# A change to a kernel

A Trainium2 kernel in raw Bass. Each change is traced through the code before it is run; then its result is given, and at the end why.

## The inputs

From the reference program:

~~~python
D_MODEL = 1024
BATCH = 1
SEQ = 256
DEPTH = 2
HEAD_DIM = 64
POOL_WIDTH = D_MODEL // 4
POOL_WINDOWS = (2, 4, 8, 16)
N_POOL_GROUPS = len(POOL_WINDOWS)
POOL_GROUP_DIM = POOL_WIDTH // N_POOL_GROUPS
CONV_WIDTH = (3 * D_MODEL) // 8
CONV_KERNEL = 31
SGU_WIDTH = D_MODEL - POOL_WIDTH - CONV_WIDTH
SGU_HEADS = SGU_WIDTH // HEAD_DIM
CHUNK = 128
D_MIX = POOL_WIDTH + CONV_WIDTH + SGU_WIDTH
D_IN = POOL_WIDTH + 2 * CONV_WIDTH + 2 * SGU_WIDTH
D_FF = ((8 * D_MODEL // 3 + 127) // 128) * 128
N_EXPERTS = 8
TOP_K = 2
D_FF_EXPERT = 7 * D_MODEL // 2
N_MOD = 6
EPS = 1e-6
CTX_LEN = 256
GRID_W = 64
HG_WIDTH = D_MODEL // 2
HG_DIM = 128
HG_HEADS = HG_WIDTH // HG_DIM
CHUNK_2 = 64
DA_WIDTH = D_MODEL // 4
DA_HEADS = 4
DA_V = DA_WIDTH // DA_HEADS
DA_QK = DA_V // 2
DA_QK_WIDTH = DA_HEADS * 2 * DA_QK
Q_BLOCK = 128
ROPE_THETA = 10000.0
ROPE_AXIS_DIM = DA_QK // 2
FT_WIDTH = D_MODEL // 4
FT_GROUPS = 4
MIX_WIDTH = HG_WIDTH + DA_WIDTH + FT_WIDTH
def setup_inputs(seed=0):
    out = dict(first_inputs(seed))
    for name, value in second_inputs(seed + 1).items():
        if name != "x":
            out[name + "_2"] = value
    return out
def setup_inputs(seed=0):
    import zlib
    import numpy as np
    out = dict(_drawn_inputs(seed))
    spreads = {}
    factors = {'conv_b': 5.903,
     'conv_ln_b': 4.011,
     'router_b': 4.011,
     'norm_g_2': 3.037,
     'hg_lb_logits_2': 8.0,
     'hg_onorm_2': 8.0,
     'da_subln_2': 8.0}
    for name, (base, spread) in spreads.items():
        noise = np.random.default_rng([zlib.crc32(name.encode()), seed]).standard_normal(out[name].shape)
        drawn = base * np.exp(spread * noise) if base else spread * noise
        out[name] = __import__('jax').numpy.asarray(drawn.astype(out[name].dtype))
    for name, factor in factors.items():
        out[name] = (out[name] * factor).astype(out[name].dtype)
    return out
~~~

## The kernel

This version passes the check below. Parts that the changes do not touch are left out, as marked.

~~~python
import math
from contextlib import ExitStack
import numpy as np
import concourse.bass as bass
from concourse import mybir
ALU = mybir.AluOpType
ACT = mybir.ActivationFunctionType
F32 = mybir.dt.float32
U8 = mybir.dt.uint8
I32 = mybir.dt.int32
AX_X = mybir.AxisListType.X
P = 128
D = 1024
KC = D // P
SEQ = 256
TX = SEQ // P
POOL_W, CONV_W, SGU_W = 256, 384, 384
CC = CONV_W // P
TAPS = 31
PAD = TAPS // 2
# ... lines 21 to 26 left out
E_ = 8
FFE = 3584
EPS = 1e-6
SLOTS = 4
HG = 512
# ... lines 32 to 36 left out
ATT_SCALE = 32 ** -0.5
POOL_WINDOWS = (2, 4, 8, 16)
class Count:
    def __init__(self):
        self.n, self.k, self.per, self.it = {}, {}, {}, None
    def up(self, sem, by=1):
        s = id(sem)
        if self.it is None:
            self.n[s] = self.n.get(s, 0) + by
            return self.n[s]
        assert s in self.per, sem
        self.k[s] = self.k.get(s, 0) + by
        return self.it * self.per[s] + (self.n.get(s, 0) + self.k[s])
    def at(self, sem):
        s = id(sem)
        now = self.n.get(s, 0) + self.k.get(s, 0)
        return now if self.it is None else self.it * self.per[s] + now
    def begin(self, it, *per):
        self.it, self.per, self.k = it, {id(s): n for s, n in per}, {}
    def end(self, passes):
        for s, n in self.per.items():
            assert self.k.get(s, 0) == n, (self.k.get(s, 0), n)
# ... lines 59 to 67 stand in the diff
def cover_tiles(T):
    return [(0, t) for t in range(4)] if T == 4 else [(b, t) for t in range(2) for b in range(2)]
# ... lines 70 to 137 left out
def program(nc, a, out, stages):
    ctx = ExitStack()
    with ctx:
        def sb(name, shape, dt=F32):
            return ctx.enter_context(nc.sbuf_tensor("sb_" + name, shape, dt))
        def sem(name):
            return ctx.enter_context(nc.semaphore(name))
        ring = [sb(f"weights{j}", [P, KC, 512]) for j in range(SLOTS)]
        x = sb("x", [P, 4, D])
        hT = sb("hT", [P, KC, 512])
        mixT = sb("mixT", [P, KC, 512])
# ... lines 149 to 151 left out
        ones = sb("ones", [P, P])
# ... lines 153 to 156 left out
        cols = sb("cols", [P, 310])
        conv_cols = sb("conv_cols", [P, 2 * CC, TAPS])
# ... lines 159 to 161 left out
        rows = sb("mod_rows", [P, 512])
# ... lines 163 to 167 left out
        eps = sb("eps", [P, 1])
# ... lines 169 to 178 left out
        PARAMS = 9216
# ... lines 180 to 183 left out
        pool_bd = view(PARAMS + 5120, 4, P)
        sgu_ln = view(PARAMS + 5632, 4, SGU_W)
        glu = view(0, CC, SEQ + 2 * PAD)
        sig = view(860, CC, SEQ)
        conv_y = view(1628, CC, SEQ)
        conv_sq = view(2396, CC, SEQ)
        pool_tok = view(3164, TX, POOL_W)
        diffT = view(3676, 2, SEQ)
# ... lines 192 to 194 left out
        lnw = view(6492, 2, SEQ)
# ... lines 196 to 203 left out
        diag1 = view(7552, KC, P)
# ... lines 205 to 267 left out
        psum = ctx.enter_context(nc.psum_tensor("banks", [P, 8, 512], F32))
        landed = [sem(f"landed{j}") for j in range(7)]
        freed = [sem(f"freed{j}") for j in range(7)]
        cond_in = sem("cond_in")
        x_in = sem("x_in")
        consts_in = sem("consts_in")
# ... lines 274 to 278 left out
        rows_copied = sem("rows_copied")
        mods_turned = sem("mods_turned")
# ... lines 281 to 290 left out
        proj = sem("proj_ready")
        dve_link = sem("dve_link")
        act_link = sem("act_link")
        glu_sig = sem("glu_sig")
        glu_done = sem("glu_done")
        pool_in = sem("pool_in")
        sgu_turned = sem("sgu_turned")
        act_copied = sem("act_copied")
        v_normed = sem("v_normed")
        pool_diff = sem("pool_diff")
        diff_copied = sem("diff_copied")
        pool_out = sem("pool_out")
        sgu_mixed = sem("sgu_mixed")
        sgu_gated = sem("sgu_gated")
        conv_done = sem("conv_done")
# ... lines 306 to 310 left out
        mix_ready = sem("mix_ready")
        w_out_done = sem("w_out_done")
# ... lines 313 to 336 left out
        last_scattered = sem("last_scattered")
        stored = sem("stored")
# ... lines 339 to 344 stand in the diff
        gu_done_e = sem("expert_gu_done")
        silu_done_e = sem("expert_silu_done")
# ... lines 347 to 351 left out
        landed2 = [sem(f"second_landed{j}") for j in range(SLOTS)]
        freed2 = [sem(f"second_freed{j}") for j in range(SLOTS)]
        def landed_of(L):
            return landed if L < 2 else landed2
        def freed_of(L):
            return freed if L < 2 else freed2
        def cond_of(L, s):
            return 0 if L < 2 else 1 + s
        def mods_of_ffn(L):
            gu, down = GU_MODS.get(L, []), DOWN_MODS.get(L, [])
            return gu + [[]] * (11 - len(gu)), down + [[]] * (6 - len(down))
# ... lines 363 to 369 stand in the diff
            return psum[:, u % 2, 0:T * P], psum[:, u % 2, T * P:2 * T * P]
        def gain_cols(L, i):
            lo = 16 * i + KC * L if L < 2 else 32 + KC * (4 * (L - 2) + 2 * i)
            return cols[:, lo:lo + KC]
        def post_cols(L, i):
            lo = 32 + KC * (4 * (L - 2) + 2 * i + 1)
            return cols[:, lo:lo + KC]
        PACKS = [(96, 0), (22, 96), (96, 118), (96, 214)]
        SGU_BANK = (4, 5, 2)
        LOGIT, TOP, EQ1, CUM, SEL1, EQ2, SEL2, SEL, DIFF, EXPD, W1, W2, COMB, POS = range(14)
        loaded = {}
# ... lines 381 to 417 left out
        LAST = 3
# ... lines 419 to 425 stand in the diff
            return psum[:, d, :]
# ... lines 427 to 430 left out
        def fourier_step(L, n):
            return (n % 2, n // 2) if n < 2 * T_OUT[L] else None
        def start_x(L):
            return sum(2 * T_OUT[m] for m in stages if m < L) + (TX if L >= 2 else 0)
# ... lines 435 to 453 left out
        T_OUT = [2, 2, 4, 2]
        slot_k1024 = [w.rearrange("p k n -> p (k n)").rearrange("p (k n) -> p k n", n=D)
                      for w in [r[:, :, :] for r in ring] + moe_ring[SLOTS:]]
        slot_k2048 = [r[:, :, :].rearrange("p k n -> p (k n)").rearrange("p (k n) -> p k n", n=2048) for r in ring]
        slot_gu = [w.rearrange("p k (h n) -> p k h n", h=2) for w in slot_k1024]
        @block.sync
# ... lines 460 to 468 stand in the diff
            turn = [0, 0]
            def next_slot():
                g = int(L >= 2)
                turn[g] += 1
                return (turn[g] - 1) % SLOTS
            def plain(src):
                j, k = next_slot(), src.shape[1]
                h = (k + 1) // 2
                claim(j)
                for lo, hi in ((0, h), (h, k)):
                    sp.dma_start(ring[j][:, lo:hi, 0:src.shape[2]], src[:, lo:hi, :]).then_inc(landed_of(L)[j], 16)
                c.up(freed_of(L)[j])
            def mods(loads):
                for M, n in loads:
                    j, (g, r) = next_slot(), divmod(n, 4)
                    claim(j)
                    for kk in range(2):
                        sp.dma_start(slot_k2048[j][:, kk, :], ada[M][:, 2 * r + kk, g * 2048:(g + 1) * 2048])\
                            .then_inc(landed_of(L)[j], 16)
                    c.up(freed_of(L)[j])
            def ffn(gate, up, down):
                with_gu, with_down = mods_of_ffn(L)
                for b in range(11):
                    j = next_slot()
                    claim(j)
                    sp.dma_start(ring[j][:, :, 0:GU], gate[:, :, b * GU:(b + 1) * GU]).then_inc(landed_of(L)[j], 16)
                    sp.dma_start(ring[j][:, :, GU:512], up[:, :, b * GU:(b + 1) * GU]).then_inc(landed_of(L)[j], 16)
# ... lines 496 to 531 left out
            for n, name in enumerate(("c", "c_2", "c_ctx_2")):
                src = a[name] if len(a[name].shape) == 1 else a[name][0]
# ... lines 534 to 538 left out
            for row, n, src in ((0, 0, a["mix_norm_g"]), (16, 0, a["ffn_norm_g"]), (0, 1, a["pool_scale"]),
                                (4, 1, a["conv_b"]), (10, 1, a["conv_ln_g"]), (16, 1, a["conv_ln_b"]),
                                (0, 2, a["ada_b"]), (0, 3, a["b_mod_2"])):
                src = src.rearrange("l (k p) -> (l k) p", p=P)
                const(packs[row:row + src.shape[0], n, :], src, consts_in)
            const(packs[32:96, 0, :], a["norm_g_2"].rearrange("l n (k p) -> (l n k) p", p=P), consts_in)
            for l in range(2):
                const(conv_raw[0:TAPS, l * CONV_W:(l + 1) * CONV_W], a["conv_w"][l], consts_in)
            mods([(0, n) for n in range(2, 4)])
            def late_consts():
                const(band, a["k_band"].rearrange("(t p) g n -> p t (g n)", p=P))
                const(sgu_raw, a["sgu_w"].rearrange("l h p q -> p (l h) q"))
                const(sgu_bias[0:1, :], a["sgu_b"].rearrange("(o l) h p -> o (l h p)", o=1))
                for l in range(2):
                    for n, name in enumerate(("sgu_ln_g", "sgu_ln_b")):
                        const(sgu_ln[:, 2 * l + n, :], a[name][l:l + 1, :].to_broadcast((P, SGU_W)))
                sp.wait_ge(pool_cleared, 1)
                for l in range(2):
# ... lines 557 to 562 stand in the diff
                const(mask_words[:, :], a["k_masks"])
                const(x[:, 2:4, :], a["ctx_2"][0].rearrange("(t p) n -> p t n", p=P))
# ... lines 565 to 578 stand in the diff
                        if L == 2:
                            sp.wait_ge(freed[j], c.at(freed[j]) - 3 * E_ * (BATCHES - 1) + 1)
                        plain(w_in2[l][:, :, lo:lo + 512])
                    sp.wait_ge(x_ready, start_x(L))
                    for dst, src in ((dft_tok, a["k_dft_tok"].rearrange("(t p) n -> p t n", p=P)),
# ... lines 584 to 587 left out
                        sp.dma_start(dst, src).then_inc(params2_in, 16)
                    if l:
                        src = a["hg_lb_logits_2"].rearrange("(o d) l n -> o (d l n)", o=1).to_broadcast((P, 4 * HG))
                        sp.dma_start(bounds.rearrange("p d l n -> p (d l n)"), src).then_inc(params2_in, 16)
# ... lines 592 to 608 left out
                sp.dma_start(out[0, t * P:(t + 1) * P, :], x[:, t, :]).then_inc(stored, 16)
            sp.wait_ge(stored, 16 * TX)
# ... lines 611 to 617 stand in the diff
            owed = []
            def tag(ins):
                if owed:
                    ins.then_inc(owed.pop(0), 1)
                return ins
            def pay(bank):
                while owed:
                    tag(pe.matmul(psum[0:1, bank, 510:512], ones[:, 0:1], ones[:, 0:2], start=True, stop=True))
            def transpose(dst, src, n=P):
                return pe.transpose(dst, src, ident[0:n, 0:n])
            turns = [0, 0]
            def take(L):
                g = int(L >= 2)
                j = turns[g] % SLOTS
                turns[g] += 1
                pe.wait_ge(landed_of(L)[j], c.up(landed_of(L)[j], 32))
                return j
            def mods_load(L, r, bank):
                j = take(L)
                for kk in range(2):
                    for q in range(4):
                        k = 2 * r + kk
                        mm = pe.matmul(psum[32 * q:32 * q + 32, bank, :], cond[:, k, :],
                                       slot_k2048[j][:, kk, q * 512:(q + 1) * 512], start=(k == 0), stop=(k == KC - 1))
                        if (kk, q) != (1, 3):
                            tag(mm)
                if r == 3:
                    mm.then_inc(rows_ready, 1)
                else:
                    tag(mm)
                owed.append(freed_of(L)[j])
            def mods_turn(M, g, bank):
                pe.wait_ge(rows_copied, c.up(rows_copied))
                for q in range(4):
                    lo = turned_at(M, g) + 12 * q
                    ins = pe.matmul(psum[:, bank, lo:lo + 12], rows[:, q * P:(q + 1) * P], strip_sel[:, :],
                                    start=True, stop=True)
# ... lines 655 to 668 stand in the diff
                    mm = pe.matmul(psum[:, first_bank + h, :], ones[:, :],
                                   diag[:, 4 * h:4 * h + 4, :].rearrange("p k f -> p (k f)"),
# ... lines 671 to 674 left out
            def turn_tile(t, bank, src=None):
                pe.wait_ge(xn_ready, c.up(xn_ready))
                for k in range(KC):
                    tr = transpose(psum[:, bank + k // 4, (k % 4) * P:(k % 4 + 1) * P],
                                   (xn[:, t % 2, :] if src is None else src)[:, k * P:(k + 1) * P])
                    if k < KC - 1:
                        tag(tr)
                tr.then_inc(xn_turned, 1)
            def tile_in():
                pe.wait_ge(hT_act, c.up(hT_act))
                pe.wait_ge(hT_dve, c.up(hT_dve))
            def project_T(L, chunks, T, place, sem):
                j = take(L)
                for ch in range(chunks):
                    for k in range(KC):
                        mm = pe.matmul(place(ch), ring[j][:, k, ch * P:(ch + 1) * P], hT[:, k, 0:T * P],
                                       start=(k == 0), stop=(k == KC - 1))
                        if k < KC - 1:
# ... lines 693 to 703 stand in the diff
                    mm.then_inc(sem, 1)
                owed.append(freed_of(L)[j])
# ... lines 706 to 715 stand in the diff
                    tr = transpose(psum[:, 2 + h // 4, (h % 4) * P:(h % 4 + 1) * P], sgu_raw[:, L * SGU_HEADS + h, :])
# ... lines 717 to 733 stand in the diff
                    dst = psum[:, SGU_BANK[n // 2], (n % 2) * SEQ:(n % 2 + 1) * SEQ]
                    pe.matmul(dst, v_n[:, t, j * P:(j + 1) * P],
                              sgu_wT[:, 2 * j:2 * j + 2, :].rearrange("p h q -> p (h q)"), start=True, stop=False)
# ... lines 737 to 753 stand in the diff
                    for n in range(2):
                        for k in range(KC):
                            mm = pe.matmul(psum[:, out_bank(L, n, t), :], mixT[:, k, t * P:(t + 1) * P], ring[j[n]][:, k, :],
                                           start=(k == 0), stop=(k == KC - 1))
                            if k < KC - 1:
                                tag(mm)
                            if t and n and k == 3:
                                if t >= 2:
                                    tile_in()
                                turn_tile(t - 1, 4)
                        mm.then_inc(w_out_done, 1)
                        if t == T_OUT[L] - 1:
                            owed.append(freed_of(L)[j[n]])
                tile_in()
            def mixer2(L):
                W = T_OUT[L]
                units = [(t, h) for t in range(W) for h in range(HEADS)]
                tiles = [0]
# ... lines 772 to 777 left out
                def attend(u):
# ... lines 779 to 782 left out
                    for m in range(2):
                        r, ch = 32 * ((2 * h + m) % 4), (2 * h + m) // 4
# ... lines 785 to 810 left out
                def tile(j, t, turned=None):
                    dst = tile_bank()
# ... lines 813 to 821 left out
                    mm.then_inc(proj, 1)
                def fourier(half, n):
                    dst = tile_bank()
# ... lines 825 to 832 left out
                    mm.then_inc(proj, 1)
# ... lines 834 to 864 left out
                for h in range(HEADS):
                    dst = tile_bank()[:, 0:W * P]
# ... lines 867 to 871 left out
                    mm.then_inc(proj, 1)
# ... lines 873 to 907 left out
                def level(n, d, lv):
                    t = SCAN[n][d]
                    dst, k, q = level_bank(d, lv), k_dec[:, n % 2, d, :], q_dec[:, n % 2, d, :]
# ... lines 911 to 991 left out
            def ffn(L, T):
# ... lines 993 to 995 left out
                def ride(loads):
                    for M, n in loads:
                        mods_load(L, n % 4, 6)
                        if n % 4 == 3:
                            waiting.append((M, n // 4))
                def turn_waiting():
                    while waiting:
                        mods_turn(*waiting.pop(0), 7)
# ... lines 1004 to 1104 left out
            def route_positions():
# ... lines 1106 to 1111 left out
                pe.matmul(psum[:, 7, 2 * E_:3 * E_], ones[:, :], sel[1], start=False, stop=True).then_inc(positions, 1)
# ... lines 1113 to 1124 left out
            def scatter(done=scattered):
# ... lines 1126 to 1130 left out
                for t in range(TX):
                    for ab in range(2):
                        for n in range(2):
                            rows = slice(64 * n, 64 * n + 64)
# ... lines 1135 to 1228 left out
            pe.wait_ge(consts_in, CONSTS)
            for n, (height, lo) in enumerate(PACKS):
                tr = transpose(psum[:, 6, lo:lo + height], packs[0:height, n, :], height)
            for n in range(2 * CC):
                tr = transpose(psum[:, 7, n * TAPS:(n + 1) * TAPS], conv_raw[0:TAPS, n * P:(n + 1) * P], TAPS)
            tr.then_inc(packs_turned, 1)
            turn_tile(0, 4)
            turn_tile(1, 1)
            pe.wait_ge(ones_set, 1)
            mods_load(0, 2, 0)
            mods_load(0, 3, 0)
            mods_turn(0, 0, 3)
            tile_in()
            tile_in()
# ... lines 1243 to 1253 stand in the diff
                    tile_in()
                    route_logits(1)
# ... lines 1256 to 1262 left out
                    turn_tile(2, 4, ctx_n[:, 0, :])
                    scatter(last_scattered)
                    tile_in()
# ... lines 1266 to 1276 left out
        def _(act):
            c = Count()
            def link(ins, sem=None):
                sem = sem or act_link
                ins.then_inc(sem, 1)
                act.wait_ge(sem, c.up(sem))
            def copy_rows(bank):
                act.wait_ge(rows_ready, c.up(rows_ready))
                act.activation(rows[:, :], psum[:, bank, :], ACT.Copy).then_inc(rows_copied, 1)
# ... lines 1286 to 1296 left out
            def square(src, junk, at, done=ss_ready):
                act.activation(junk, src, ACT.Square, accum_out=st[:, at:at + 1]).then_inc(done, 1)
# ... lines 1299 to 1306 left out
            def y_square(done, t, n, bank):
# ... lines 1308 to 1312 left out
                else:
                    act.activation(st[:, YR + t:YR + t + 1], st[:, YS + 2 * t + 1:YS + 2 * t + 2], ACT.Sqrt, bias=first,
                                   scale=1.0 / D).then_inc(root_ready, 1)
# ... lines 1316 to 1322 left out
            def out_norm(L):
                for t in range(T_OUT[L]):
                    if L >= 2:
                        y_square(w_out_done, t, 0, out_bank(L, 0, t))
                        if t:
                            norm_copy(L, 1, t - 1, 4)
                        y_square(w_out_done, t, 1, out_bank(L, 1, t))
                        x_root(t, junk_of[2])
                    else:
                        c.up(w_out_done, 2)
                        if t:
                            norm_copy(L, 1, t - 1, 4)
                        x_root(t, junk_of[L])
            def mixer1(L):
# ... lines 1337 to 1346 stand in the diff
                act.wait_ge(proj, c.up(proj, 3))
                act.activation(uT[:, 0:2, :].rearrange("p c t -> p (c t)"), psum[:, 0, :], ACT.Copy)
                act.activation(uT[:, 2, :], psum[:, 1, 0:SEQ], ACT.Copy).then_inc(act_copied, 1)
                act.wait_ge(sgu_turned, c.up(sgu_turned))
# ... lines 1351 to 1372 stand in the diff
                    g, b = 96 + 10 + 3 * L + ch, 96 + 16 + 3 * L + ch
                    ins = act.activation(mixT[:, 2 + ch, 0:SEQ], conv_y[:, ch, :], ACT.Silu,
                                         bias=cols[:, b:b + 1], scale=cols[:, g:g + 1])
                ins.then_inc(mix_ready, 1)
                copy_gate(0, 4)
                out_norm(L)
            def mixer2(L):
                W = T_OUT[L]
                units = W * HEADS
                def copied(dst, f):
                    act.wait_ge(proj, c.up(proj))
                    act.activation(dst, psum[:, tiles[0] % 2, 0:dst.shape[1]], f).then_inc(in_copied, 1)
                    tiles[0] += 1
                def attention(u):
                    if 0 <= u - 1 < units:
                        act.wait_ge(attn_wT, c.up(attn_wT))
                        n = 4 if (u - 1) // HEADS < TX else 2
                        act.activation(wT[:, (u - 1) % 2, 0:n, :].rearrange("p k q -> p (k q)"),
                                       psum[:, 6, 0:n * P], ACT.Copy).then_inc(attn_wT_sb, 1)
                    if u < units:
                        act.wait_ge(attn_max, c.up(attn_max))
                        N = 512 if u // HEADS < TX else SEQ
                        for m in range(2):
                            ins = act.activation(probs[:, m, 0:N], psum[:, 2 + 2 * (u % 2) + m, 0:N], ACT.Exp,
                                                 bias=st[:, NMX + m:NMX + m + 1], scale=ATT_SCALE,
                                                 accum_out=st[:, DEN + m:DEN + m + 1])
                        ins.then_inc(attn_exp, 1)
                    if 2 <= u < units + 2 and (u - 2) % HEADS == HEADS - 1:
                        act.wait_ge(attn_o, c.up(attn_o, HEADS))
                        act.activation(od_tok[:, (u - 2) // HEADS, :], psum[:, 7, 0:256], ACT.Copy).then_inc(attn_o_sb, 1)
                tiles = [0]
# ... lines 1404 to 1455 left out
                for n, step in enumerate(SCAN):
                    if n:
                        for d in range(2):
                            act.wait_ge(kd_turned[d], c.up(kd_turned[d]))
                            act.activation(kd_tok[:, d, :], turn_bank(d), ACT.Copy).then_inc(kd_ready[d], 1)
# ... lines 1461 to 1574 left out
            act.wait_ge(cond_in, COND)
# ... lines 1576 to 1578 left out
            act.wait_ge(x_in, X_IN)
            for t in range(TX):
                deviation(t, junk_of[0])
            copy_rows(0)
# ... lines 1583 to 1586 left out
            for L in stages:
# ... lines 1588 to 1591 left out
                if L == 1:
                    norm_copy(1, 1, 1, 4)
# ... lines 1594 to 1600 stand in the diff
                            moe(batch)
                    act.wait_ge(mods_ready, c.up(mods_ready))
# ... lines 1603 to 1608 left out
                else:
                    ffn(L, T_OUT[L])
        @block.vector
        def _(dve):
            c = Count()
            TT = dve.tensor_tensor
            TS = dve.tensor_scalar
            STT = dve.scalar_tensor_tensor
            def link(ins, sem=None):
                sem = sem or dve_link
                ins.then_inc(sem, 1)
                dve.wait_ge(sem, c.up(sem))
            def mods_to_columns(M, groups, bank):
                for g in groups:
                    lo = turned_at(M, g)
                    at = lambda ap: ap.rearrange("p (b q) s -> p q b s", q=4)
                    bias = cols[:, 118 + 48 * M + 16 * g:118 + 48 * M + 16 * (g + 1)].rearrange("p (n o) -> p n o", o=1)
                    ins = TT(at(modcol[:, M % 2, 16 * g:16 * (g + 1), :]),
                             psum[:, bank, lo:lo + 48].rearrange("p (q b s) -> p q b s", q=4, b=4),
                             at(bias.to_broadcast((P, 16, 3))), ALU.add)
                link(ins)
# ... lines 1630 to 1634 left out
            def gate_columns(L, i):
                for s in range(1 if L < 2 else 2):
                    m = modcol[:, L % 2, 24 * i:24 * i + 24, cond_of(L, s)]
                    if L < 2:
                        ins = dve.tensor_copy(gcol[:, L % 2, i, s, :], m[:, 16:24])
                    else:
                        ins = TT(gcol[:, L % 2, i, s, :], m[:, 16:24], post_cols(L, i), ALU.mult)
                return ins
            def head_columns():
                dve.wait_ge(mods_turned, c.up(mods_turned))
# ... lines 1645 to 1653 left out
            def diagonal(dst, L, i, s):
                g = gcol[:, L % 2, i, s, :].rearrange("p (k o) -> p k o", o=1)
                TT(dst, ident[:, :].rearrange("p (o f) -> p o f", o=1).to_broadcast((P, KC, P)),
                   g.to_broadcast((P, KC, P)), ALU.mult).then_inc(diag_ready, 1)
# ... lines 1658 to 1689 left out
            def normed_add(t):
                inverse(YR + t)
                STT(x[:, t, :], ybuf[:, t, :], st[:, YR + t:YR + t + 1], x[:, t, :], ALU.mult, ALU.add).then_inc(x_ready, 1)
                c.up(x_ready)
            def out_norm(L):
                dve.wait_ge(gate_ready, c.up(gate_ready, max(T_OUT[L] // 2, 1)))
                for t in range(T_OUT[L]):
                    step = gated_add if L < 2 else gate_half
                    step(w_out_done, t, 0, out_bank(L, 0, t))
                    if t:
                        norm_copy(L, 1, t - 1, 4)
                    step(w_out_done, t, 1, out_bank(L, 1, t))
# ... lines 1702 to 1704 left out
            def mixer1(L):
                dve.wait_ge(proj, c.up(proj, 2))
                dve.wait_ge(glu_sig, c.up(glu_sig))
                dve.memset(glu[:, :, 0:PAD], 0.0)
# ... lines 1709 to 1719 stand in the diff
                    dve.wait_ge(late_in, LATE)
                for t in range(TX):
                    v = psum[:, 4 + t, 0:SGU_W]
                    link(TS(v_n[:, t, :], v, st[:, AGG + 2 * t:AGG + 2 * t + 1], st[:, VR + t:VR + t + 1],
                            ALU.subtract, ALU.mult))
# ... lines 1725 to 1744 stand in the diff
                    t, j = n // CC, n % CC
                    for h in range(2):
                        r = slice(64 * h, 64 * h + 64)
# ... lines 1748 to 1772 stand in the diff
                copied = c.at(in_copied)
                c.up(in_copied, len(FIRST_TILES[L]))
# ... lines 1775 to 1809 left out
                def forget(d, t):
# ... lines 1811 to 1813 left out
                    TS(f, f, -1.0, 1.0, ALU.mult, ALU.add).then_inc(forget_ready, 1)
                def attention_max(u):
# ... lines 1816 to 1819 left out
                    TS(st[:, NMX:NMX + 2], st[:, MX:MX + 2], -ATT_SCALE, None, ALU.mult).then_inc(attn_max, 1)
                def attention_weights(u):
# ... lines 1822 to 1826 left out
                    STT(weights[:, u % 2, 0:N], probs[:, 1, 0:N], st[:, RDEN + 1:RDEN + 2], weights[:, u % 2, 0:N],
                        ALU.mult, ALU.add).then_inc(attn_w, 1)
# ... lines 1829 to 1883 left out
                def level(n, d, lv):
# ... lines 1885 to 1903 left out
                    dst = whole(n, d) if lv == 0 else products(d, 2 * m)
# ... lines 1905 to 1958 left out
            def ffn(L, T):
# ... lines 1960 to 1969 left out
                groups = [(M, n // 4) for loads in sum(mods_of_ffn(L), []) for M, n in loads if n % 4 == 3]
                if groups:
                    dve.wait_ge(mods_turned, c.up(mods_turned, len(groups)))
# ... lines 1973 to 1991 left out
            def route():
# ... lines 1993 to 1997 left out
                bias = router_bias.rearrange("p (o e) -> p o e", o=1).to_broadcast((P, TX, E_))
# ... lines 1999 to 2010 left out
                TT(R(SEL), R(SEL1), R(SEL2), ALU.add).then_inc(selected, 1)
# ... lines 2012 to 2024 left out
                TS(flag[:, :], rt[:, W1, 0, 1:2], float(CAP), None, ALU.is_gt).then_inc(routed, 1)
# ... lines 2026 to 2096 left out
            dve.wait_ge(x_in, X_IN)
# ... lines 2098 to 2100 left out
            dve.tensor_copy(cols[:, :], psum[:, 6, 0:310])
            dve.tensor_copy(conv_cols[:, :, :].rearrange("p c k -> p (c k)"), psum[:, 7, 0:2 * CC * TAPS]).then_inc(cols_ready, 1)
# ... lines 2103 to 2106 left out
            for L in stages:
                if L < 2:
                    mixer1(L)
                    out_norm(L)
                    diagonal(diag1 if L == 0 else diag_moe, L, 1, 0)
# ... lines 2112 to 2117 stand in the diff
                    with dve.If(over > 0):
                        for batch in range(1, BATCHES):
                            moe(batch)
                    dve.tensor_copy(st[:, 60:61], eps[:, :]).then_inc(last_y_copied, 1)
# ... lines 2122 to 2125 left out
                    for t in range(TX):
                        inverse(RS + t)
                        STT(x[:, t, :], x[:, t, :], st[:, RS + t:RS + t + 1], final_gain, ALU.mult, ALU.mult)\
# ... lines 2129 to 2142 left out
        def _(pool):
# ... lines 2144 to 2147 left out
            pool.memset(ones[:, :], 1.0).then_inc(ones_set, 1)
            pool.memset(pool_bd, 0.0).then_inc(pool_cleared, 1)
# ... lines 2150 to 2176 left out
~~~

## The check

Each version is built for the chip and then run in the instruction-level simulator with its race detector on. The run must end, and the outputs must be finite and agree with the reference within bounds. A version can fail by a data race, a semaphore race, a deadlock, NaN or inf, wrong values, a read of memory that it has not written, or a refusal by the build. The simulator fills memory that was never written with NaN and refuses most reads of bytes that still belong to an earlier tile.

## Change 1, to the kernel above

~~~diff
--- before.py
+++ after.py
@@ -59,9 +59,9 @@
             self.n[s] = self.n.get(s, 0) + n * passes
         self.it, self.per, self.k = None, {}, {}
 MOD_GROUPS = 3
-MIXER_MODS = {0: (0, (1, 2)), 1: (2, (1, 2))}
+MIXER_MODS = {0: (0, (1, 2)), 1: (2, (2,))}
 GU_MODS = {0: [[], [(1, 0), (1, 1)]] + [[(1, n)] for n in range(2, 11)], 2: [[(3, n)] for n in range(11)]}
-DOWN_MODS = {0: [[(1, 11)]] + [[(2, n)] for n in range(4)], 2: [[(3, 11)]]}
+DOWN_MODS = {0: [[(1, 11)]] + [[(2, n), (2, n + 1)] for n in (0, 2, 4, 6)], 2: [[(3, 11)]]}
 FIRST_TILES = {2: [(0, 2), (0, 3), (1, 2), (0, 0), (0, 1), (1, 3), (1, 0), (1, 1)],
                3: [(b, t) for b in range(2) for t in range(4)]}
 TURNED_IN = {2: {2: 0, 3: 1}, 3: {0: 2, 1: 3}}
@@ -339,6 +339,8 @@
         var_ready = sem("var_ready")
         root_ready = sem("root_ready")
         late_in = sem("late_in")
+        rest_in = sem("rest_in")
+        pool_mixed = sem("pool_mixed")
         pool_cleared = sem("pool_cleared")
         ones_set = sem("ones_set")
         router_in = sem("router_in")
@@ -363,7 +365,7 @@
         def mods_of_mixer(L):
             return MIXER_MODS.get(L, (None, ()))
         def turned_at(M, g):
-            return (144 if M == 2 and g == 0 else 0) + 48 * g
+            return (144 if M == 2 and g < 2 else 0) + 48 * g
         def ff_banks(u, T):
             if T == 4:
                 return psum[:, 2 * (u % 2), :], psum[:, 2 * (u % 2) + 1, :]
@@ -419,7 +421,7 @@
         FIRST = {2: 0, 3: 1, 0: 0, 1: 1}
         MX, NMX, DEN, RDEN, LAM, HS = 24, 26, 28, 30, 32, 36
         def out_bank(L, n, t):
-            return (4, 0, 2, 6)[t] + n if L >= 2 and T_OUT[L] == 4 else (4, 6)[t] + n if L >= 2 else (2, 6)[t] + n
+            return (4, 0, 2, 6)[t] + n if L >= 2 and T_OUT[L] == 4 else (4, 6)[t] + n if L >= 2 else ((0, 1), (6, 2))[t][n]
         def down_bank(T, n, t):
             return ((4, 5, 0, 1), (2, 3, 4, 5))[n][t] if T == 4 else 2 + 2 * n + t
         def o_bank(d):
@@ -460,9 +462,11 @@
         def _(sp):
             c = Count()
             L = 0
-            def const(dst, src, sem=late_in):
+            def const_in(dst, src, sem):
                 sp.dma_start(dst, src).then_inc(sem, 16)
                 loaded[id(sem)] = loaded.get(id(sem), 0) + 16
+            def const(dst, src, sem=late_in):
+                const_in(dst, src, sem)
             def claim(j, it=0, step=0):
                 frd = freed_of(L)[j]
                 sp.wait_ge(frd, it + (c.at(frd) + step + 1))
@@ -557,6 +561,8 @@
                     for g in range(4):
                         h = g % 2
                         const(pool_bd[64 * h:64 * h + 64, 2 * l + g // 2, 64 * h:64 * h + 64], a["pool_w"][l, g])
+            def rest_consts():
+                const = lambda dst, src: const_in(dst, src, rest_in)
                 const(final_gain, a["final_norm_g"].rearrange("(o n) -> o n", o=1).to_broadcast((P, D)))
                 const(later[:, :], a["k_later"])
                 const(eye[:, :], a["k_eye"])
@@ -565,14 +571,19 @@
                 const(rope[:, :, :, :], a["k_rope"].rearrange("(t p) s n -> p t s n", p=P))
             for L in stages:
                 if L < 2:
+                    M, groups = mods_of_mixer(L)
+                    with_in = [(M, 4 * g + r) for g in groups for r in range(4)]
                     for s, (lo, w) in enumerate(C1_COLS):
+                        if s == SLOTS:
+                            mods(with_in[:1])
                         plain(w_in1[L][:, :, lo:lo + w])
                         if L == 0 and s == SLOTS - 1:
                             late_consts()
-                    M, groups = mods_of_mixer(L)
-                    mods([(M, 4 * g + r) for g in groups for r in range(4)])
+                    mods(with_in[1:])
                     for n in range(2):
                         plain(w_out1[L][:, :, n * 512:(n + 1) * 512])
+                    if L == 0:
+                        rest_consts()
                 else:
                     l = L - 2
                     for j, lo in enumerate(C2_COLS[:SLOTS]):
@@ -611,7 +622,7 @@
         def banks(lo, n=1):
             return psum[:, lo, :] if n == 1 else psum[:, lo:lo + n, :]
         PAR2 = {2: 80, 3: 80 + 96} if 2 in stages else {3: 96}
-        COND, X_IN, CONSTS, LATE = (loaded[id(n)] for n in (cond_in, x_in, consts_in, late_in))
+        COND, X_IN, CONSTS, LATE, REST = (loaded[id(n)] for n in (cond_in, x_in, consts_in, late_in, rest_in))
         @block.tensor
         def _(pe):
             c = Count()
@@ -655,14 +666,6 @@
                     if q < 3:
                         tag(ins)
                 ins.then_inc(mods_turned, 1)
-            def mods_window(L, M, groups):
-                for g in groups:
-                    for r in range(4):
-                        mods_load(L, r, g % 2)
-                        if r == 0 and g > groups[0]:
-                            mods_turn(M, g - 1, 3)
-                if groups:
-                    mods_turn(M, groups[-1], 3)
             def spread(first_bank, diag):
                 pe.wait_ge(diag_ready, c.up(diag_ready))
                 for h in range(2):
@@ -693,11 +696,10 @@
                             tag(mm)
                 mm.then_inc(sem, 1)
                 owed.append(freed_of(L)[j])
-            def project(L, w, tiles, place, sem, src=hT):
-                j = take(L)
+            def project(L, j, w, tiles, place, sem):
                 for t in tiles:
                     for k in range(KC):
-                        mm = pe.matmul(place(t), src[:, k, t * P:(t + 1) * P], ring[j][:, k, 0:w],
+                        mm = pe.matmul(place(t), hT[:, k, t * P:(t + 1) * P], ring[j][:, k, 0:w],
                                        start=(k == 0), stop=(k == KC - 1))
                         if k < KC - 1:
                             tag(mm)
@@ -706,10 +708,14 @@
             def mixer1(L):
                 project_T(L, CC, TX, lambda ch: psum[:, ch // 2, (ch % 2) * SEQ:(ch % 2 + 1) * SEQ], proj)
                 project_T(L, CC, TX, lambda ch: psum[:, 2 + ch // 2, (ch % 2) * SEQ:(ch % 2 + 1) * SEQ], proj)
-                project(L, POOL_W, range(TX), lambda t: psum[:, 6 + t, 0:POOL_W], pool_in)
-                project(L, SGU_W, range(TX), lambda t: psum[:, 4 + t, 0:SGU_W], proj)
+                project(L, take(L), POOL_W, range(TX), lambda t: psum[:, 6, t * POOL_W:(t + 1) * POOL_W], pool_in)
+                M, groups = mods_of_mixer(L)
+                v_slot = take(L)
+                mods_load(L, 0, 7)
+                project(L, v_slot, SGU_W, range(TX), lambda t: psum[:, 4 + t, 0:SGU_W], proj)
                 pe.wait_ge(glu_done, c.up(glu_done))
                 project_T(L, CC, TX, lambda ch: psum[:, ch // 2, (ch % 2) * SEQ:(ch % 2 + 1) * SEQ], proj)
+                mods_load(L, 1, 7)
                 if L == 0:
                     pe.wait_ge(late_in, LATE)
                 for h in range(SGU_HEADS):
@@ -717,17 +723,17 @@
                     if h == 0:
                         tag(tr)
                 tr.then_inc(sgu_turned, 1)
-                pe.wait_ge(act_copied, c.up(act_copied))
+                for r in (2, 3):
+                    mods_load(L, r, 7)
+                pe.wait_ge(act_copied, c.up(act_copied, 2))
                 for j in range(2):
                     for t in range(TX):
-                        mm = pe.matmul(psum[:, 6 + j, :], pool_tok[:, t, j * P:(j + 1) * P],
+                        mm = pe.matmul(psum[:, j, :], pool_tok[:, t, j * P:(j + 1) * P],
                                        band[:, t, j * 512:(j + 1) * 512], start=(t == 0), stop=(t == TX - 1))
+                        if (j, t) == (0, 0):
+                            tag(mm)
                 mm.then_inc(pool_diff, 1)
-                pe.wait_ge(diff_copied, c.up(diff_copied))
-                for j in range(2):
-                    mm = pe.matmul(psum[:, 6 + j, 0:SEQ], pool_bd[:, 2 * L + j, :], diffT[:, j, :], start=True, stop=True)
-                mm.then_inc(pool_out, 1)
-                pe.wait_ge(act_copied, c.up(act_copied, 2))
+                pe.wait_ge(act_copied, c.up(act_copied))
                 pe.wait_ge(v_normed, c.up(v_normed))
                 for n in range(TX * CC):
                     t, j = n // CC, n % CC
@@ -737,17 +743,63 @@
                     lo = (L * SGU_HEADS + 2 * j) * P
                     mm = pe.matmul(dst, ones[0:1, :], sgu_bias[0:1, lo:lo + 2 * P], start=False, stop=True)
                 mm.then_inc(sgu_mixed, 1)
-                mods_window(L, *mods_of_mixer(L))
+                mods_turn(M, groups[0], 3)
+                pe.wait_ge(diff_copied, c.up(diff_copied))
+                for j in range(2):
+                    mm = pe.matmul(psum[:, j, 0:SEQ], pool_bd[:, 2 * L + j, :], diffT[:, j, :], start=True, stop=True)
+                mm.then_inc(pool_out, 1)
+                if len(groups) > 1:
+                    mods_load(L, 0, 6)
+                    mods_load(L, 1, 6)
                 pe.wait_ge(conv_done, c.up(conv_done))
                 for ch in range(CC):
-                    mm = pe.matmul(psum[:, 0, 0:SEQ], ones[:, :], conv_y[:, ch, :], start=(ch == 0), stop=(ch == CC - 1))
+                    mm = pe.matmul(psum[:, 7, 0:SEQ], ones[:, :], conv_y[:, ch, :], start=(ch == 0), stop=(ch == CC - 1))
+                    if ch == 0:
+                        tag(mm)
                 mm.then_inc(conv_sum, 1)
+                if len(groups) > 1:
+                    mods_load(L, 2, 6)
+                    mods_load(L, 3, 6)
+            def conv_squares():
                 pe.wait_ge(conv_squared, c.up(conv_squared))
                 for ch in range(CC):
-                    mm = pe.matmul(psum[:, 1, 0:SEQ], ones[:, :], conv_sq[:, ch, :], start=(ch == 0), stop=(ch == CC - 1))
+                    mm = pe.matmul(psum[:, 7, 0:SEQ], ones[:, :], conv_sq[:, ch, :], start=(ch == 0), stop=(ch == CC - 1))
                 mm.then_inc(conv_ssum, 1)
+            def out_proj1(L):
+                w = [take(L), take(L)]
+                def rows(t, n, ks):
+                    for k in ks:
+                        mm = pe.matmul(psum[:, out_bank(L, n, t), :], mixT[:, k, t * P:(t + 1) * P], ring[w[n]][:, k, :],
+                                       start=(k == 0), stop=(k == 4))
+                        if k != 4:
+                            tag(mm)
+                    return mm
+                pool, conv, sgu = (0, 1), (2, 3, 4), (5, 6, 7)
+                pe.wait_ge(pool_mixed, c.up(pool_mixed))
+                rows(0, 0, pool)
+                rows(0, 1, pool)
+                conv_squares()
+                pe.wait_ge(sgu_gated, c.up(sgu_gated))
+                rows(1, 1, pool)
+                rows(0, 0, sgu)
+                rows(0, 1, sgu)
                 spread(4, diag1)
                 c.up(gate_ready)
+                M, groups = mods_of_mixer(L)
+                if len(groups) > 1:
+                    mods_turn(M, groups[1], 3)
+                rows(1, 0, pool)
+                rows(1, 0, sgu)
+                pe.wait_ge(mix_ready, c.up(mix_ready))
+                for n in range(2):
+                    rows(0, n, conv).then_inc(w_out_done, 1)
+                rows(1, 1, sgu)
+                rows(1, 0, conv).then_inc(w_out_done, 1)
+                owed.append(freed_of(L)[w[0]])
+                turn_tile(0, 4)
+                rows(1, 1, conv).then_inc(w_out_done, 1)
+                owed.append(freed_of(L)[w[1]])
+                tile_in()
             def out_proj(L):
                 j = [take(L), take(L)]
                 for t in range(T_OUT[L]):
@@ -1243,11 +1295,12 @@
             for L in stages:
                 if L < 2:
                     mixer1(L)
-                    pe.wait_ge(mix_ready, c.up(mix_ready))
+                    out_proj1(L)
                 else:
                     mixer2(L)
-                out_proj(L)
+                    out_proj(L)
                 if L == 1:
+                    pe.wait_ge(rest_in, REST)
                     pe.wait_ge(router_in, c.up(router_in, 48))
                     route_logits(0)
                     turn_tile(1, 4)
@@ -1337,10 +1390,8 @@
                 act.wait_ge(proj, c.up(proj, 2))
                 act.activation(sig[:, 0:2, :].rearrange("p c t -> p (c t)"), psum[:, 2, :], ACT.Sigmoid)
                 act.activation(sig[:, 2, :], psum[:, 3, 0:SEQ], ACT.Sigmoid).then_inc(glu_sig, 1)
-                for t in range(TX):
-                    act.wait_ge(pool_in, c.up(pool_in))
-                    ins = act.activation(pool_tok[:, t, :], psum[:, 6 + t, 0:POOL_W], ACT.Copy)
-                ins.then_inc(act_copied, 1)
+                act.wait_ge(pool_in, c.up(pool_in, TX))
+                act.activation(pool_tok.rearrange("p t n -> p (t n)"), psum[:, 6, :], ACT.Copy).then_inc(act_copied, 1)
                 act.wait_ge(var_ready, c.up(var_ready, 2))
                 act.activation(st[:, VR:VR + TX], st[:, AGG + 1:AGG + 2 * TX:2], ACT.Sqrt, bias=eps[:, :])\
                     .then_inc(root_ready, 1)
@@ -1351,22 +1402,25 @@
                 act.activation(sgu_wT[:, 0:4, :].rearrange("p h q -> p (h q)"), psum[:, 2, :], ACT.Copy)
                 act.activation(sgu_wT[:, 4:6, :].rearrange("p h q -> p (h q)"), psum[:, 3, 0:2 * P], ACT.Copy)\
                     .then_inc(act_copied, 1)
+                groups = mods_of_mixer(L)[1]
+                copy_rows(7)
                 act.wait_ge(pool_diff, c.up(pool_diff))
                 for j in range(2):
                     for h in range(2):
                         ins = act.activation(diffT[64 * h:64 * h + 64, j, :],
-                                             psum[64 * h:64 * h + 64, 6 + j, h * SEQ:(h + 1) * SEQ], ACT.Copy)
+                                             psum[64 * h:64 * h + 64, j, h * SEQ:(h + 1) * SEQ], ACT.Copy)
                 ins.then_inc(diff_copied, 1)
                 act.wait_ge(pool_out, c.up(pool_out))
                 for j in range(2):
-                    act.activation(mixT[:, j, 0:SEQ], psum[:, 6 + j, 0:SEQ], ACT.Copy,
-                                   scale=cols[:, 96 + 2 * L + j:97 + 2 * L + j])
-                for g in mods_of_mixer(L)[1]:
-                    copy_rows(g % 2)
+                    ins = act.activation(mixT[:, j, 0:SEQ], psum[:, j, 0:SEQ], ACT.Copy,
+                                         scale=cols[:, 96 + 2 * L + j:97 + 2 * L + j])
+                ins.then_inc(pool_mixed, 1)
                 act.wait_ge(conv_centred, c.up(conv_centred))
                 act.activation(conv_sq, conv_y, ACT.Square).then_inc(conv_squared, 1)
+                if len(groups) > 1:
+                    copy_rows(6)
                 act.wait_ge(conv_ssum, c.up(conv_ssum))
-                act.activation(lnw[:, 1, :], psum[:, 1, 0:SEQ], ACT.Sqrt, bias=eps[:, :], scale=1.0 / CONV_W)\
+                act.activation(lnw[:, 1, :], psum[:, 7, 0:SEQ], ACT.Sqrt, bias=eps[:, :], scale=1.0 / CONV_W)\
                     .then_inc(root_ready, 1)
                 act.wait_ge(conv_normed, c.up(conv_normed))
                 for ch in range(CC):
@@ -1594,7 +1648,7 @@
                     copy_gate_rows()
                     act.wait_ge(route_exp_in, c.up(route_exp_in))
                     act.activation(rt[:, EXPD, :, 0], rt[:, DIFF, :, 0], ACT.Exp).then_inc(route_exp, 1)
-                    act.wait_ge(late_in, LATE)
+                    act.wait_ge(rest_in, REST)
                     over = moe(0)
                     with act.If(over > 0):
                         for batch in range(1, BATCHES):
@@ -1709,11 +1763,28 @@
                 dve.memset(glu[:, :, PAD + SEQ:], 0.0)
                 TT(glu[:, 0:2, PAD:PAD + SEQ], psum[:, 0, :].rearrange("p (c t) -> p c t", c=2), sig[:, 0:2, :], ALU.mult)
                 TT(glu[:, 2, PAD:PAD + SEQ], psum[:, 1, 0:SEQ], sig[:, 2, :], ALU.mult).then_inc(glu_done, 1)
+                dve.wait_ge(glu_done, c.up(glu_done))
+                def taps(some):
+                    for k in some:
+                        for ch in range(CC):
+                            g = glu[:, ch, k:k + SEQ]
+                            w = conv_cols[:, L * CC + ch, k:k + 1]
+                            if k == 0:
+                                ins = TS(conv_y[:, ch, :], g, w, cols[:, 100 + 3 * L + ch:101 + 3 * L + ch], ALU.mult, ALU.add)
+                            else:
+                                dve.wait_ge(dve_link, c.at(dve_link) - (CC - 1))
+                                ins = STT(conv_y[:, ch, :], g, w, conv_y[:, ch, :], ALU.mult, ALU.add)
+                            ins.then_inc(conv_done if (k, ch) == (TAPS - 1, CC - 1) else dve_link, 1)
+                            if (k, ch) != (TAPS - 1, CC - 1):
+                                c.up(dve_link)
+                taps(range(0, 15))
                 for t in range(TX):
                     dve.wait_ge(proj, c.up(proj))
                     link(dve.bn_stats(st[:, BN:BN + 6], psum[:, 4 + t, 0:SGU_W]))
                     dve.bn_aggr(st[:, AGG + 2 * t:AGG + 2 * t + 2], st[:, BN:BN + 6]).then_inc(var_ready, 1)
                     dve.wait_ge(var_ready, c.up(var_ready))
+                c.up(proj)
+                taps(range(15, 18))
                 dve.wait_ge(root_ready, c.up(root_ready))
                 link(dve.reciprocal(st[:, VR:VR + TX], st[:, VR:VR + TX]))
                 if L == 0:
@@ -1725,20 +1796,7 @@
                     link(TT(v_n[:, t, :], v_n[:, t, :], sgu_ln[:, 2 * L, :], ALU.mult))
                     ins = TT(v_n[:, t, :], v_n[:, t, :], sgu_ln[:, 2 * L + 1, :], ALU.add)
                 ins.then_inc(v_normed, 1)
-                c.up(proj)
-                dve.wait_ge(glu_done, c.up(glu_done))
-                for k in range(TAPS):
-                    for ch in range(CC):
-                        g = glu[:, ch, k:k + SEQ]
-                        w = conv_cols[:, L * CC + ch, k:k + 1]
-                        if k == 0:
-                            ins = TS(conv_y[:, ch, :], g, w, cols[:, 100 + 3 * L + ch:101 + 3 * L + ch], ALU.mult, ALU.add)
-                        else:
-                            dve.wait_ge(dve_link, c.at(dve_link) - (CC - 1))
-                            ins = STT(conv_y[:, ch, :], g, w, conv_y[:, ch, :], ALU.mult, ALU.add)
-                        ins.then_inc(conv_done if (k, ch) == (TAPS - 1, CC - 1) else dve_link, 1)
-                        if (k, ch) != (TAPS - 1, CC - 1):
-                            c.up(dve_link)
+                taps(range(18, TAPS))
                 dve.wait_ge(act_copied, c.up(act_copied, 3))
                 dve.wait_ge(sgu_mixed, c.up(sgu_mixed))
                 for n in range(TX * CC):
@@ -1748,25 +1806,28 @@
                         lo = (n % 2) * SEQ + h * P
                         ins = TT(mixT[r, 5 + j, t * P:(t + 1) * P], uT[r, j, t * P:(t + 1) * P],
                                  psum[r, SGU_BANK[n // 2], lo:lo + P], ALU.mult)
+                ins.then_inc(sgu_gated, 1)
                 dve.wait_ge(conv_done, c.up(conv_done))
                 dve.wait_ge(conv_sum, c.up(conv_sum))
-                link(TS(lnw[:, 0, :], psum[:, 0, 0:SEQ], 1.0 / CONV_W, None, ALU.mult))
+                link(TS(lnw[:, 0, :], psum[:, 7, 0:SEQ], 1.0 / CONV_W, None, ALU.mult))
                 def rows_of(i):
                     return lnw[:, i, :].rearrange("p (o t) -> p o t", o=1).to_broadcast((P, CC, SEQ))
                 TT(conv_y, conv_y, rows_of(0), ALU.subtract).then_inc(conv_centred, 1)
                 dve.wait_ge(conv_centred, c.up(conv_centred))
+                M, groups = mods_of_mixer(L)
+                dve.wait_ge(mods_turned, c.up(mods_turned))
+                mods_to_columns(M, groups[:1], 3)
+                if L == 0:
+                    link(gate_columns(0, 0))
+                diagonal(diag1, L, 0, 0)
                 dve.wait_ge(root_ready, c.up(root_ready))
                 link(dve.reciprocal(lnw[:, 1, :], lnw[:, 1, :]))
                 TT(conv_y, conv_y, rows_of(1), ALU.mult).then_inc(conv_normed, 1)
-                M, groups = mods_of_mixer(L)
-                if groups:
-                    dve.wait_ge(mods_turned, c.up(mods_turned, len(groups)))
-                    mods_to_columns(M, groups, 3)
                 if L == 0:
+                    dve.wait_ge(mods_turned, c.up(mods_turned))
+                    mods_to_columns(M, groups[1:], 3)
                     scale_columns(0, 1)
-                    gate_columns(0, 0)
                     link(gate_columns(0, 1))
-                diagonal(diag1, L, 0, 0)
             def mixer2(L):
                 W = T_OUT[L]
                 X = lambda ap: ap.rearrange("p (o n) -> p o n", o=1)
@@ -2112,6 +2173,7 @@
                 else:
                     mixer2(L)
                 if L == 1:
+                    dve.wait_ge(rest_in, REST)
                     norm_copy(1, 1, 1, 4)
                     route()
                     over = moe(0)
~~~

### Trace

1. Hunks in order.
 - MIXER_MODS[1] becomes (2,); DOWN_MODS[0] carries M=2, n=0..7 in pairs.
 - New semaphores `rest_in` and `pool_mixed`; `turned_at` gives 144 and 192 to M=2, g=0,1.
 - `out_bank` for L<2: t=0 uses banks 0,1 and t=1 uses banks 6,2.
 - SP: `rest_consts` is split from `late_consts`; one mods load moves before the fifth plain load.
 - PE: `mods_window` goes; `project` receives its slot; mods loads move to banks 7 and 6; pool moves to banks 6, then 0,1; conv sums move to bank 7; `out_proj1` splits k.
 - ACT: one pool copy, `copy_rows(7)` and `copy_rows(6)`, `pool_mixed`, a `rest_in` wait.
 - DVE: taps are split 0-14, 15-17, 18-30; `sgu_gated` is signalled; `diagonal` comes earlier; columns are split; a `rest_in` wait is added.

2. Do the SP and PE slot sequences still agree? SP for L=0: four plain, mods r0, plain (u), mods r1-r3, group 2 r0-r3, two w_out. PE: a, b, pool, `v_slot = take(L)`, `mods_load(L, 0, 7)`, u, loads 1, 2, 3, then 0, 1, 2, 3 in bank 6, then two takes in `out_proj1`. They are equal. For L=1 the list is n=8..11 and PE skips the second group. Equal again.

3. Can a claim wait on a freed increment that stays in `owed`? Number the L=0 takes p0 to p14. w_out p13 and p14 reuse the slots of p9 and p10. p9 is tagged in the next mods load; p10 by `if ch == 0: tag(mm)` in the conv sum. Both precede the takes. For L=1, w_out p9 and p10 need p5 (u, tagged in load 1) and p6 (load 1, tagged by the h==0 transpose). No cycle. In `rows`, k=4 is untagged and takes `w_out_done`, so no instruction carries two increments.

4. Banks 0,1: u is written after `glu_done`, ACT reads it and raises the second `act_copied`. PE waits for `c.up(act_copied, 2)` before pool_diff writes 0,1. `diff_copied` precedes pool_out. ACT's final read raises `pool_mixed`, and `rows(0, 0, pool)` waits for it. Closed.

5. Bank 6: both pool tiles use disjoint column halves, one group finishing before the next starts; the PSUM page of the Trainium skill says a start clears bits, not data. ACT waits for both tiles (`c.up(pool_in, TX)`). Group 2 loads bank 6 after `act_copied`; `rows(1, 0, pool)` follows `mods_turn(M, groups[1], 3)`, which waits for `rows_copied`, so `copy_rows(6)` is over. In L=1 the pool copy was the last reader.

6. Bank 7: mods r0-r3 accumulate in four separate quadrants with nothing else written there. `copy_rows(7)` precedes `mods_turn(groups[0])`, whose wait precedes the conv sum. DVE reads the sum into lnw, then `conv_centred`, ACT's `conv_squared`, and only then the squares. Ordered.

7. Banks 2 to 5: sgu weights leave 2,3 at the third `act_copied`; v leaves 4,5 by `v_normed`. DVE gating reads 4,5,2 and raises `sgu_gated`; bank 2 (`rows(1, 1, pool)`) and `spread(4, diag1)` come after that wait. Bank 3: does the second turn collide with DVE reading the first? DVE runs `mods_to_columns(M, groups[:1], 3)`, which links, then `diagonal` raises `diag_ready`; PE's spread waits for it before the second turn. Closed.

8. The `rows` buffer: `copy_rows(6)` waits for `rows_ready` from load r=3, which is behind the first turn on PE. The tensor engine page says MATMULs complete in program order, so the turn has finished reading.

9. Accumulation: every bank starts at k=0 in the pool part and stops at k=4. Order 0,1,5,6,7,2,3,4 covers all eight. mixT 0,1 are covered by `pool_mixed`, 5-7 by `sgu_gated`, 2-4 by `mix_ready`. `w_out_done` arrives as (0,0), (0,1), (1,0), (1,1), as the consumers count it.

10. Taps: for k>0 the wait is `c.at(dve_link) - 2`, which names (k-1, ch). At k=15 two bn links lie between; each waits for the full count, so (14, ch) is complete. At k=18, after the v_n links, the same holds. `proj` counts 2, then 3, 4, then 5 skipped by `c.up(proj)`; ACT's total is also 5.

11. Deadlock walk at the tail. ACT: pool_mixed, conv_squared, `copy_rows(6)`, conv_ssum. PE: loads 2,3 of group 2, pool_mixed, squares, sgu_gated, spread, turn, mix_ready. DVE: sgu_gated, conv_centred, first columns, diagonal, then root_ready. Each wait has its producer earlier in another stream. `turn_tile(0, 4)` follows the third `w_out_done`, and its `xn_ready` wait stands behind DVE's `gate_ready`, so banks 4,5 have been read.

12. Columns: gate 16:24 lies in group 1, so `gate_columns(0, 0)` has it; scale and the second gate lie in group 2 and come after the second wait. They are now behind `diagonal`, but DVE reaches `out_norm` only afterwards, and the transpose PE makes for `norm_copy` waits on `xn_ready`; its incrementing line is left out.

13. Pairs in the FFN: groups (2,0) and (2,1) end at down steps 2 and 4; bank 7 columns reach 240. modcol[:,0,16:32] is rewritten after layer 0's gates were copied to gcol and its norm finished. The consuming loops are derived from the lists where printed (`len(groups)`); the rest is left out.

14. `rest_in`: later, eye, masks, context and rope are first needed at L==1 or afterwards; PE and DVE wait before routing and ACT waits before `moe(0)`. REST is formed from `loaded` after SP is traced.

15. Remaining question: whether `route_logits(0)` in L=1 can run while DVE still reads bank 2 for (1,1); its bank is left out.

16. No printed line gives a failure. The riskiest new access is the second turn into bank 3, closed by `pe.wait_ge(diag_ready, ...)` in `spread`. The forecast is a pass, with a PSUM race at the hidden router bank as the remaining doubt.

Verdict before the run: it passes the check (chance of passing: 75 in 100).

### Result

The version passed the check. It also gave the right result on a Trainium2 chip.

## Why change 1 passed

A near version failed with a data race:

~~~text
PsumBankConflict: PSUM bank conflict (core 0): PE WRITE(banks) and the earlier DVE READ(banks) both use PSUM bank 3, partitions 0-31, and nothing orders them: the earlier instruction is DVE instruction #139 and engine PE is only synchronized with DVE instructions through #138.
Prior Instruction I-15067 : DVE TensorTensor wait:S[mods_turned]>=2 out=[dt.float32@sb_modcol_set+48:[[288, 128], [3, 4], [12, 4], [1, 3]]] in=[dt.float32@banks_set+1584:[[4096, 128], [1, 48]], dt.float32@sb_cols_set+134:[[310, 128], [1, 4], [4, 4], [0, 3]]] op=AluOpType.add  update:S[dve_link]++1
[cut]
~~~

From that version to this one:

~~~diff
--- before.py
+++ after.py
@@ -62,5 +62,5 @@
 MIXER_MODS = {0: (0, (1, 2)), 1: (2, (2,))}
 GU_MODS = {0: [[], [(1, 0), (1, 1)]] + [[(1, n)] for n in range(2, 11)], 2: [[(3, n)] for n in range(11)]}
-DOWN_MODS = {0: [[(1, 11), (2, 0)], [(2, 1), (2, 2)], [(2, 3), (2, 4)], [(2, 5), (2, 6)], [(2, 7)]], 2: [[(3, 11)]]}
+DOWN_MODS = {0: [[(1, 11)]] + [[(2, n), (2, n + 1)] for n in (0, 2, 4, 6)], 2: [[(3, 11)]]}
 FIRST_TILES = {2: [(0, 2), (0, 3), (1, 2), (0, 0), (0, 1), (1, 3), (1, 0), (1, 1)],
                3: [(b, t) for b in range(2) for t in range(4)]}
@@ -761,5 +761,4 @@
                     mods_load(L, 2, 6)
                     mods_load(L, 3, 6)
-                    mods_turn(M, groups[1], 3)
             def conv_squares():
                 pe.wait_ge(conv_squared, c.up(conv_squared))
@@ -778,6 +777,6 @@
                 pool, conv, sgu = (0, 1), (2, 3, 4), (5, 6, 7)
                 pe.wait_ge(pool_mixed, c.up(pool_mixed))
-                for t, n in ((0, 0), (0, 1), (1, 0)):
-                    rows(t, n, pool)
+                rows(0, 0, pool)
+                rows(0, 1, pool)
                 conv_squares()
                 pe.wait_ge(sgu_gated, c.up(sgu_gated))
@@ -787,4 +786,8 @@
                 spread(4, diag1)
                 c.up(gate_ready)
+                M, groups = mods_of_mixer(L)
+                if len(groups) > 1:
+                    mods_turn(M, groups[1], 3)
+                rows(1, 0, pool)
                 rows(1, 0, sgu)
                 pe.wait_ge(mix_ready, c.up(mix_ready))
~~~

The easiest place to break was bank 3. In layer 0 the first turn writes columns 48 to 95 there, `mods_to_columns(M, groups[:1], 3)` reads them on DVE, and the second turn writes columns 96 to 143. Disjoint columns do not help: the Trainium skill's PSUM page says two engines on one bank and quadrant collide at any address.

The passing version issues `mods_turn(M, groups[1], 3)` after `spread(4, diag1)`. On DVE the read ends in `link(ins)`, and only then does `diagonal(diag1, L, 0, 0)` raise `diag_ready`. `spread` begins with `pe.wait_ge(diag_ready, c.up(diag_ready))`, so the read has completed before PE writes the bank again.

The near version issued the second turn straight after `mods_load(L, 3, 6)`. The DVE instruction in its message waits for `mods_turned` of 2 and reads the banks at +1584, which is 3 * 512 + 48: the group 1 read. The message leaves the PE write unnamed; it is likely the second turn. That turn waited for `rows_copied`, which ACT raises in `copy_rows(6)` after its `conv_centred` wait. This likely orders PE behind DVE #138 but not behind the read, #139. That the bank must be ordered comes from the message and the PSUM page.

The trace in hindsight. The forecast was right. Step 7 decided it: it asked about bank 3, followed the first read through its link and `diagonal` to `diag_ready`, and placed the second turn behind `spread`. Step 16 named the same access and the same line.



Steps 12, 13 and 15 rested partly on left-out lines: the signal for `xn_ready`, the FFN loops, and the bank of `route_logits`. The run settles the doubts of steps 15 and 16 about the router bank and the `diag1` neighbours as far as the simulator's race detector goes; the chip run shows a right result, not that every order there is enforced.

To carry over. When a PE write moves among waits, check that a wait issued before it covers the last read of that PSUM bank by another engine, even at other columns; a wait on a different engine may cover only the instructions before that read.
